# A change to a kernel

A Trainium2 kernel in Tile for eight cores. Each change is traced through the code before it is run; then its result is given, and at the end why.

## The inputs

From the reference program:

~~~python
D_MODEL = 1024
BATCH = 1
SEQ = 256
DEPTH = 2
N_A_LAYERS = DEPTH // 2
N_B_LAYERS = DEPTH - N_A_LAYERS
CONV_WIDTH = 3
FFN_HIDDEN = -(-8 * D_MODEL // (3 * 256)) * 256
N_HEADS = 16
N_KV_GROUPS = 4
HEADS_PER_GROUP = N_HEADS // N_KV_GROUPS
HEAD_DIM = 64
L_CMP = 32
D_CMP = 16
L_SLC = 64
N_SEL = 16
WINDOW = 512
CMP_HIDDEN = 256
Q_BLOCK = 64
N_KV_SETS = 6
RMS_EPS = 1e-5
NEG_INF = -1e30
FORCE_BONUS = 1e4
kernel_name = "yoco_shortconv_nsa_hybrid"
_drawn_inputs = setup_float32
def setup_float32(seed: int = 0) -> dict:
    key = jax.random.key(0)
    ks = jax.random.split(key, 24)
    def w(k, shape, fan_in):
        return jax.random.normal(k, shape, jnp.float32) * (fan_in ** -0.5)
    def gain(k, shape):
        return 1.0 + 0.02 * jax.random.normal(k, shape, jnp.float32)
    D, F = D_MODEL, FFN_HIDDEN
    kv_w = N_KV_GROUPS * HEAD_DIM
    qg_w = N_HEADS * HEAD_DIM + 3 * N_HEADS
    return {
        "x": jax.random.normal(ks[0], (BATCH, SEQ, D), jnp.float32),
        "a_norm": gain(ks[1], (N_A_LAYERS, D)),
        "a_w_in": w(ks[2], (N_A_LAYERS, D, 3 * D), D),
        "a_conv": w(ks[3], (N_A_LAYERS, CONV_WIDTH, D), CONV_WIDTH),
        "a_w_out": w(ks[4], (N_A_LAYERS, D, D), D),
        "kv_norm": gain(ks[5], (D,)),
        "w_kv": w(ks[6], (D, N_KV_SETS * kv_w), D),
        "cmp_pe_k": 0.02 * jax.random.normal(ks[7], (L_CMP, HEAD_DIM), jnp.float32),
        "cmp_w1_k": w(ks[8], (L_CMP * HEAD_DIM, CMP_HIDDEN), L_CMP * HEAD_DIM),
        "cmp_w2_k": w(ks[9], (CMP_HIDDEN, HEAD_DIM), CMP_HIDDEN),
        "cmp_pe_v": 0.02 * jax.random.normal(ks[10], (L_CMP, HEAD_DIM), jnp.float32),
        "cmp_w1_v": w(ks[11], (L_CMP * HEAD_DIM, CMP_HIDDEN), L_CMP * HEAD_DIM),
        "cmp_w2_v": w(ks[12], (CMP_HIDDEN, HEAD_DIM), CMP_HIDDEN),
        "b_norm": gain(ks[13], (N_B_LAYERS, D)),
        "b_w_qg": w(ks[14], (N_B_LAYERS, D, qg_w), D),
        "b_w_o": w(ks[15], (N_B_LAYERS, N_HEADS * HEAD_DIM, D), N_HEADS * HEAD_DIM),
        "f_norm": gain(ks[16], (DEPTH, D)),
        "f_w_gu": w(ks[17], (DEPTH, D, 2 * F), D),
        "f_w_down": w(ks[18], (DEPTH, F, D), F),
        "final_norm": gain(ks[19], (D,)),
    }
def setup_float32(seed=0):
    import zlib
    import numpy as np
    out = dict(_drawn_inputs(seed))
    spreads = {}
    factors = {'kv_norm': 8.0,
     'cmp_pe_k': 26.177,
     'cmp_pe_v': 64.0,
     'b_norm': 8.0,
     'f_norm': 3.616,
     'final_norm': 8.043}
    for name, (base, spread) in spreads.items():
        noise = np.random.default_rng([zlib.crc32(name.encode()), seed]).standard_normal(out[name].shape)
        drawn = base * np.exp(spread * noise) if base else spread * noise
        out[name] = __import__('jax').numpy.asarray(drawn.astype(out[name].dtype))
    for name, factor in factors.items():
        out[name] = (out[name] * factor).astype(out[name].dtype)
    return out
def setup_inputs():
    return {k: jnp.asarray(v).astype(jnp.bfloat16) for k, v in setup_float32(0).items()}
~~~

## The kernel

This version passes the check below. Parts that the changes do not touch are left out, as marked.

~~~python
import numpy as np
import ml_dtypes
from concourse import mybir
import concourse.bass as bass
F32 = mybir.dt.float32
F16 = mybir.dt.float16
BF = mybir.dt.bfloat16
I32 = mybir.dt.int32
AF = mybir.ActivationFunctionType
ALU = mybir.AluOpType
AX = mybir.AxisListType
ALL8 = ("core_a", "core_b", "hbm")
T = 128
FH = 352
def input_shard_spec():
    return {
        "a_conv": (None, None, ALL8),
        "a_w_out": (None, None, ALL8),
        "kv_norm": (ALL8,),
        "w_kv": (ALL8, None),
        "b_norm": (None, ALL8),
        "b_w_qg": (None, ALL8, None),
        "b_w_o": (None, None, ALL8),
        "f_norm": (None, ALL8),
        "f_w_down": (None, ALL8, None),
    }
def _consts(nc):
    eye = np.eye(128)
    c16 = np.zeros((128, 67), np.float16)
    c16[np.arange(128), 3 + 4 * (np.arange(128) % 16)] = 1
    mask = np.where(np.arange(128)[None, :] <= np.arange(128)[:, None], 0.0, -1e30)
    t = np.arange(256)
    vis = np.where((np.arange(15) * 16 + 31)[None, :] <= t[:, None], 0.0, -1e30)
    cm = vis.reshape(2, 128, 15).transpose(1, 0, 2).reshape(128, 30)
    rv = (np.arange(128) >= 31).astype(np.float64)[:, None]
    cbf = np.concatenate([mask, cm, rv], 1).astype(ml_dtypes.bfloat16)
    q = (np.arange(64)[:, None] // 4 == np.arange(64)[None, :] // 4).astype(np.float32)
    c32 = q.astype(np.float32)
    slopes = 2.0 ** (-8.0 * np.arange(1, 17) / 16)
    hi = slopes.astype(np.float16)
    lo = (slopes - hi.astype(np.float64)).astype(np.float16)
    qa = np.zeros((2, 8, 2, 256), np.float16)
    for c in range(8):
        for hd in range(2):
            qa[0, c, hd] = hi[2 * c + hd]
            qa[1, c, hd] = lo[2 * c + hd]
    pos = np.arange(256)
    cen = np.arange(15) * 16 + 15.5
    ka = np.concatenate([pos, pos, cen])[None].repeat(2, 0).astype(np.float16)
    return (nc.inline_tensor(eye.astype(ml_dtypes.bfloat16), name="k_eye"), nc.inline_tensor(c16, name="k_c16"), nc.inline_tensor(eye.astype(np.float16), name="k_id"),
            nc.inline_tensor(cbf, name="k_cbf"), nc.inline_tensor(c32, name="k_c32"),
            nc.inline_tensor(qa.reshape(2, 8, 512), name="k_qa"), nc.inline_tensor(ka, name="k_ka"))
def kernel(tc, ins, outs):
    nc = tc.nc
    V, S, G, PE, SY = nc.vector, nc.scalar, nc.gpsimd, nc.tensor, nc.sync
    out = outs[0]
    pid = nc.sync.partition_id()
    pidv = nc.vector.partition_id()
    deye, d16, did, dbf, d32, dqa, dka = _consts(nc)
    H = range(2)
    with tc.sbuf_pool(name="w", bufs=1) as wp, tc.sbuf_pool(name="wk", bufs=2) as wk, \
            tc.psum_pool(name="mm", bufs=5) as pm, tc.psum_pool(name="tp", bufs=2) as pt, \
            tc.psum_pool(name="wm", bufs=1) as pw, \
            tc.manual_schedule():
        def mm(name="mm"):
            return pm.tile([128, 512], F32, name=name, tag="mm")
        def tp(name="tp"):
            return pt.tile([128, 1024], F16, name=name, tag="tp")
        def sb(name, shape, dt=F16):
            return wp.tile(shape, dt, name=name)
        def tmp(name, shape, dt=F32):
            return wk.tile(shape, dt, name=name, tag=name)
        def bt(ap, shape):
            return ap.unsqueeze(len(ap.shape)).to_broadcast(shape)
        flight = []
        def dep(i, on):
            tc.add_manual_dep(i.ins, on.ins.name, mybir.DependencyInfo(
                mybir.DependencyClass.Sync, mybir.DependencyReason.DATA), reason="load window")
        def load(out_, in_, gated=True, after=None):
            i = SY.dma_start(out=out_, in_=in_)
            if after is not None:
                dep(i, after)
            if gated:
                if len(flight) >= 6:
                    tc.add_manual_dep(i.ins, flight[-6].ins.name, mybir.DependencyInfo(
                        mybir.DependencyClass.Sync, mybir.DependencyReason.DATA), reason="bounded queue")
                flight.append(i)
            return i
        xt = [sb(f"xt{h}", [128, 1024], BF) for h in H]
        eyeb = sb("eyeb", [128, 128], BF)
        ga8 = sb("ga8", [8, 128], BF)
        gst = sb("gst", [4, 128], BF)
        identbf = eyeb[:]
        SY.dma_start(out=xt[0][:], in_=ins["x"][0, 0:T, :])
        SY.dma_start(out=xt[1][:], in_=ins["x"][0, T:2 * T, :])
        S.dma_start(out=eyeb[:], in_=deye[:, :])
        S.dma_start(out=ga8[:], in_=ins["a_norm"][0].rearrange("(j p) -> j p", p=128))
        gcv = sb("gcv", [3, 128], BF)
        dumb = sb("dumb", [128, 512], BF)
        V.memset(dumb[:], 0.0)
        ones32 = sb("ones32", [128, 128], F32)
        V.memset(ones32[:], 1.0)
        onesb = sb("onesb", [128, 1], BF)
        V.memset(onesb[:], 1.0)
        kvr = sb("kvr", [128, 2, 8, 18])
        vt = [sb(f"vt{h}", [128, 2, 65]) for h in H]
        vc = sb("vc", [15, 65])
        for t in vt:
            G.memset(t[:, :, 64:65], 1.0)
        G.memset(vc[:, 64:65], 1.0)
        idle = pw.tile([128, 512], F32, name="idle")
        epst = sb("epst", [128, 1], F32)
        V.memset(epst[:], 1e-5)
        def preload(func):
            t = tmp("tbl", [128, 1])
            S.activation(out=t[:], in_=ones32[:, 0:1], func=func)
        preload(AF.Sqrt)
        def warm(n, cols=512):
            for _ in range(n):
                PE.matmul(idle[:, 0:cols], dumb[:, 0:128], dumb[:, 0:cols], start=True, stop=True)
        wview = ins["a_w_in"][0].rearrange("(k p) (t c) -> p k t c", p=128, t=3)
        win = [sb(f"win{t}", [128, 8, 128], BF) for t in range(3)]
        def load_win(t):
            for k in (0, 4):
                load(win[t][:, k:k + 4, :], wview[:, k:k + 4, t, bass.ds(pid * 128, 128)])
        load_win(1)
        load_win(2)
        G.dma_start(out=gcv[:], in_=ins["a_conv"][0])
        G.dma_start(out=gst[0:2, :], in_=ins["f_norm"][:, :])
        G.dma_start(out=gst[2:3, :], in_=ins["kv_norm"][:].unsqueeze(0))
        G.dma_start(out=gst[3:4, :], in_=ins["b_norm"][:, :])
        load_win(0)
        pe = [sb(f"pe{i}", [16, 128], BF) for i in range(2)]
        c16 = sb("c16", [128, 67])
        id16 = sb("id16", [128, 128])
        ident16 = id16[:]
        xown = sb("xown", [128, 2, 128], BF)
        wout = sb("wout", [128, 8, 128], BF)
        load(wout[:], ins["a_w_out"][0].rearrange("(p j) c -> p j c", j=8))
        wgu = [sb(f"wgu{l}", [128, 8, 2, FH], BF) for l in range(2)]
        wdn = [sb(f"wdn{l}", [128, 3, 1024], BF) for l in range(2)]
        def load_gu(l, which=range(8), after=None):
            gv = ins["f_w_gu"][l].rearrange("(k p) (t c) -> p k t c", p=128, t=2)
            for w in which:
                t, k0 = w // 4, 2 * (w % 4)
                load(wgu[l][:, k0:k0 + 2, t, :], gv[:, k0:k0 + 2, t, bass.ds(pid * FH, FH)], after=after)
        def load_dn(l, after=None):
            for k in range(2):
                load(wdn[l][:, k, :], ins["f_w_down"][l, 128 * k:128 * k + 128, :], after=after)
            load(wdn[l][0:96, 2, :], ins["f_w_down"][l, 256:352, :])
# ... lines 151 to 155 left out
        qT = sb("qT", [66, 2, 256])
        kT = sb("kT", [66, 2, 256])
        kcT = sb("kcT", [66, 15])
        w1 = [sb(f"w1{i}", [128, 16, 256], BF) for i in range(2)]
        w2 = [sb(f"w2{i}", [128, 2, 64], BF) for i in range(2)]
        wo = sb("wo", [128, 8, 128], BF)
        pmat = sb("pmat", [128, 1024])
        gfin = sb("gfin", [64, 256], BF)
        G.memset(pmat[:], 0.0)
        def load_mid(after):
            load(wkvr[:], ins["w_kv"].rearrange("p (t g d) -> p t g d", t=6, g=4), after=after)
            load_dn(0)
            load(wqgr[:], ins["b_w_qg"][0])
            for i, n in enumerate("kv"):
                load(pe[i][:], ins[f"cmp_pe_{n}"].rearrange("(a b) d -> a (b d)", b=2), False)
            for i, n in enumerate("kv"):
                load(w2[i][:], ins[f"cmp_w2_{n}"].rearrange("(k p) c -> p k c", p=128), False)
            load(qT[64:66, :, :].rearrange("p a b -> p (a b)"), dqa[:, bass.ds(pid, 1), :].rearrange("a o b -> a (o b)"), False)
            load(kT[64:66, :, :].rearrange("p a b -> p (a b)"), dka[:, 0:512], False)
            load(kcT[64:66, :], dka[:, 512:527], False)
            load(cbf[:], dbf[:, :])
        def load_w1(i, after, qs=range(4)):
            for q in qs:
                load(w1[i][:, 4 * q:4 * q + 4, :], ins[f"cmp_w1_{'kv'[i]}"][512 * q:512 * q + 512, :].rearrange("(k p) c -> p k c", p=128), after=after)
        def load_rest(after):
            load_w1(1, after)
            load(wo[:], ins["b_w_o"][0].rearrange("(p j) c -> p j c", j=8))
            load_gu(1)
        def load_last(after):
            load_dn(1, after)
            load(pmat[:, bass.ds(pid * 128, 128)], did[:, :], False)
            load(c16[:], d16[:, :])
            load(c32[:], d32[:, :], False)
            load(gfin[:], ins["final_norm"].rearrange("(j c) -> j c", j=4).unsqueeze(0).to_broadcast([16, 4, 256]), False)
        mask = cbf[:, 0:128]
        def rsqrt16(v, name):
# ... lines 192 to 200 left out
            return o, steps
        def run(*lists):
            for i in range(max(len(l) for l in lists)):
                for l in lists:
                    if i < len(l):
                        l[i]()
        bu_all = [sb(f"bu_all{h}", [128, 8, T]) for h in H]
        o_all = [sb(f"o_all{h}", [128, 8, T]) for h in H]
        hg_all = [[sb(f"hg_all{i}{h}", [128, 8, T]) for h in H] for i in range(3)]
        ss_all = [[sb(f"ss_all{i}{h}", [128, 8, 1], F32) for h in H] for i in range(3)]
        p_all = [sb(f"p_all{h}", [128, 8, T]) for h in H]
        f_cuts = (((0, 512), (512, 512)), ((0, 512), (512, 256), (768, 256)))
        f_all = [[sb(f"f_all{h}{i}", [128, n]) for i, (_, n) in enumerate(f_cuts[h])] for h in H]
        y_all = [[sb("y_all0", [64, 8, 256], BF)], [sb(f"y_all1{i}", [32, 8, 256], BF) for i in H]]
        wka = sb("wka", [128, 8, 256])
        wkq = sb("wkq", [128, 8, 128])
        wkv_ = sb("wkv_", [128, 8, 134])
        shared = [t[:] for t in (*bu_all, *o_all, *hg_all[0], *hg_all[1], *hg_all[2], *ss_all[0], *ss_all[1], *ss_all[2], *p_all, *f_all[0], *f_all[1], *y_all[0], *y_all[1], wka, wkq, wkv_)]
        with tc.collective(replica_groups=[list(range(8))], shared_outs=shared, sems=len(shared)) as cc:
            sems = iter(cc.sems)
            def send(dst, src, **kw):
                s = next(sems)
                inc = cc.remote_dma_broadcast_einops(dst, src, remote_sem=s, **kw)
                cc.wait_inc(s, inc, acquire=[dst])
            AG = "R p f -> S p R f"
            AGX = dict(repeat="R (q j) t -> S (R q) j t", sizes={"j": 8})
# ... lines 227 to 229 left out
            ss0 = sb("ss0", [128, 2], F32)
            gap = mm("gap").bitcast(BF)
            PE.transpose(gap[:, 0:8], ga8[:], eyeb[0:8, 0:8])
            PE.transpose(gap[:, 8:11], gcv[:], eyeb[0:3, 0:3])
            gA = sb("gA", [128, 8], F32)
            V.tensor_copy(out=gA[:], in_=gap[:, 0:8])
            gC = sb("gC", [128, 3], F32)
            V.tensor_copy(out=gC[:], in_=gap[:, 8:11])
            cvd = sb("cvd", [128, 3, 128], BF)
            for j in range(3):
                G.tensor_scalar(out=cvd[:, j, :], in0=identbf, scalar1=gC[:, j:j + 1], scalar2=None, op0=ALU.mult)
            xps = {}
            for h, ks, ps in ((0, range(4), tp("xpa")), (0, range(4, 8), tp("xpb")), (1, range(4), mm("xpc")), (1, range(4, 8), mm("xpd"))):
                ps = ps[:].bitcast(BF)
                for k in ks:
                    o = ps[:, (k - ks[0]) * 128:(k - ks[0] + 1) * 128]
# ... lines 246 to 268 left out
            pcv = [[mm("pcv0"), mm("pcv0")], [mm("pcv1")] * 2, None]
            def inproj(t, hs=H, ks=range(8)):
                for h in hs:
                    o = pcv[t][h][:, 0:T] if t == 0 else pcv[t][h][:, h * T:(h + 1) * T]
                    for k in ks:
                        PE.matmul(o, win[t][:, k, :], xT[h][k // 2][:, k % 2, :], start=k == 0, stop=k == 7)
            inproj(1)
            prr0 = tp("prr0").bitcast(F32)
            for h in H:
                PE.matmul(prr0[:, h * T:(h + 1) * T], r16[:, h:h + 1].to_broadcast([128, 128]), ident16, start=True, stop=True)
            rq0 = sb("rq0", [128, 256], F32)
            S.activation(out=rq0[:], in_=prr0[:, 0:256], func=AF.Square)
# ... lines 281 to 296 left out
            FG = [gT[:, 0:1], gT[:, 1:2]]
            GK, GB = gT[:, 2:3], gT[:, 3:4]
# ... lines 299 to 318 left out
            def part_ss(i, h, sq):
                pss = mm("pss")
                PE.matmul(pss[:, 0:1], sq[:], onesb[:], start=True, stop=True)
                return lambda: V.tensor_scalar_add(out=ssb[i][h][:], in0=pss[:, 0:1], scalar1=128 * 1e-5)
            def send_ss(i, h):
                send(ss_all[i][h][:], ssb[i][h][:], repeat=AG)
# ... lines 325 to 328 left out
            def out_proj(i, wt, all_, res, gain, nw):
# ... lines 330 to 346 left out
                if i == 0:
                    load_gu(0, (5, 6, 7), sq_[-1])
                    load_mid(e_)
                else:
                    load_last(sq_[-1])
            out_proj(0, wout, bu_all, lambda h: (xown[:, h, :], identbf), FG[0], 4)
            preload(AF.Tanh)
            KS = ((0, 128), (1, 128), (2, 96))
            def ffn(l, i, down, mid=None, then=None):
# ... lines 356 to 359 left out
                def gu(h, t, ks):
                    for k in ks:
                        m_ = PE.matmul((pg, pu)[t][h][:, 0:FH], hg_all[i][h][:, k, :], wgu[l][:, k, t, :], start=k == 0, stop=k == 7)
# ... lines 363 to 372 left out
                def turn(h):
# ... lines 374 to 377 left out
                    E = S.copy if h == 0 else V.tensor_copy
# ... lines 379 to 407 left out
            def evac2(dst, ps, h, hf):
                (V.tensor_copy if h == 1 and hf == 1 else S.copy)(out=dst, in_=ps)
            def down0(h, actT, between=None):
                part = tmp("part", [128, 8, T], F16)
                for hf in range(2):
# ... lines 413 to 434 left out
            wsv = sb("wsv", [128, 8, 134])
# ... lines 436 to 445 left out
            def scale_q():
                G.tensor_scalar_mul(out=wsv[:, :, 128:134], in0=wqgr[:, 1024:1072].rearrange("p (s c) -> p s c", s=8), scalar1=GB)
                V.tensor_scalar_mul(out=wsq[:], in0=wqgr[:, 0:1024].rearrange("p (s c) -> p s c", s=8), scalar1=GB)
            def put_pe():
                for i in range(2):
                    ps = tp("peps").bitcast(BF)
                    PE.transpose(ps[:, 0:16], pe[i][:], eyeb[0:16, 0:16])
                    V.tensor_copy(out=kvr[:, i, :, 16], in_=ps[:, 0:8])
                    V.tensor_copy(out=kvr[:, i, :, 17], in_=ps[:, 8:16])
            ffn(0, 0, down0, mid=scale_a, then=put_pe)
            warm(1)
            add_ss = [None] * 2
            bias = sb("bias", [128, 2, 2], F32)
            def total(h):
                ps = mm("psum")
                PE.matmul(ps[:, 0:T], ident16, hr[0][h][:], start=True, stop=False)
                for r in range(8):
                    PE.matmul(ps[:, 0:T], ident16, p_all[h][:, r, :], start=False, stop=r == 7)
                e_ = V.tensor_copy(out=hgs[1][h][:], in_=ps[:, 0:T])
                if h == 0:
                    load_w1(0, e_, (1,))
                send(hg_all[1][h][:], hgs[1][h][:], repeat=AG)
                return square(ps[:, 0:T])
            sqa = total(0)
            warm(2)
            sqb = total(1)
            load_w1(0, sq_[-1], (2, 3))
            add_ss[0] = part_ss(1, 0, sqa)
            add_ss[0]()
            send_ss(1, 0)
            pkv, pk_, pq_, pvv = mm("pkv"), mm("pk_"), mm("pq_"), mm("pvv")
            prr = tp("prr").bitcast(F32)
            def half(h):
                return slice(h * T, (h + 1) * T)
            def proj(j, h):
                x = hg_all[1][h]
                for k in range(8):
                    if j < 3:
                        w = (wka[:, k, 0:128], wka[:, k, 128:256], wkq[:, k, :])[j]
                        o = (pkv[:, half(h)], pk_[:, half(h)], pq_[:, half(h)])[j]
                        m_ = PE.matmul(o, w, x[:, k, :], start=k == 0, stop=k == 7)
                    else:
                        m_ = PE.matmul(pvv[:, 134 * h:134 * h + 134], x[:, k, :], wkv_[:, k, :], start=k == 0, stop=k == 7)
                return m_
            rb1 = sb("rb1", [128, 256], F32)
            rv, rvh, rv16 = sb("rv", [128, 2], F32), sb("rvh", [128, 2], F32), sb("rv16", [128, 2])
            def rstd_rows():
                for h in H:
                    PE.matmul(prr[:, h * T:(h + 1) * T], rv16[:, h:h + 1].to_broadcast([128, 128]), ident16, start=True, stop=True)
                S.copy(out=rb1[:], in_=prr[:, 0:256])
            def cells(ap, e):
                return ap.rearrange("p (n l e) -> p e l n", l=8, e=2)[:, e]
            vraw = sb("vraw", [128, 8, 16], F32)
            def evac_kr():
                for e in range(2):
                    o_ = V.tensor_mul(out=kvr[64 * e:64 * e + 64, 0, :, 0:16], in0=cells(pkv[0:64, 0:256], e), in1=cells(rb1[0:64, :], e))
                return o_
            def evac_vr():
                for e in range(2):
                    S.copy(out=vraw[64 * e:64 * e + 64, :, :], in_=cells(pkv[64:128, 0:256], e))
            def scale_vr():
                for e in range(2):
                    p = slice(64 * e, 64 * e + 64)
                    G.tensor_mul(out=kvr[p, 1, :, 0:16], in0=vraw[p], in1=cells(rb1[p, :], e))
            def evac_k():
                for b in range(2):
                    V.tensor_mul(out=kT[0:64, b, :], in0=pk_[64 * b:64 * b + 64, 0:256], in1=rb1[64 * b:64 * b + 64, :])
            def evac_q():
                for hd in range(2):
                    V.scalar_tensor_tensor(out=qT[0:64, hd, :], in0=pq_[64 * hd:64 * hd + 64, 0:256], scalar=0.125,
                                           in1=rb1[64 * hd:64 * hd + 64, :], op0=ALU.mult, op1=ALU.mult)
            gate = sb("gate", [128, 2, 6], F32)
            def evac_v(h):
                V.tensor_scalar_mul(out=vt[h][:, :, 0:64], in0=pvv[:, 134 * h:134 * h + 128].rearrange("p (a b) -> p a b", a=2), scalar1=rv[:, h:h + 1])
            def gates():
                for h in H:
                    S.activation(out=gate[:, h, :], in_=pvv[:, 134 * h + 128:134 * h + 134], func=AF.Tanh, scale=rvh[:, h:h + 1])
                G.tensor_scalar(out=gate[:], in0=gate[:], scalar1=0.5, scalar2=0.5, op0=ALU.mult, op1=ALU.add)
                G.tensor_mul(out=gate[:, 0, 0:6:3], in0=gate[:, 0, 0:6:3], in1=cbf[:, 158:159].to_broadcast([128, 2]))
            def bc(ap, n):
                return ap.unsqueeze(1).to_broadcast([ap.shape[0], n, ap.shape[1]])
            nm, P, PT, ET, po, so, pso = ([None] * 2 for _ in range(7))
            sc = [[], []]
            def masks(hd):
                sc[0].append(mm("s"))
                PE.matmul(sc[0][hd][:, 0:256].rearrange("p (u k) -> p u k", u=2), identbf, bc(mask, 2), start=True, stop=False)
            def scores(h, hd):
                if h == 0:
                    PE.matmul(sc[0][hd][:, 0:256], qT[:, hd, 0:T], kT[:, :, 0:T], start=False, stop=True)
                else:
                    s = mm("s")
                    PE.matmul(s[:], qT[:, hd, T:2 * T], kT[:, :, :], start=True, stop=False)
                    PE.matmul(s[:].rearrange("p (b k) -> p b k", b=2)[:, :, T:2 * T], identbf, bc(mask, 2), start=False, stop=True)
                    sc[1].append(s)
            def maxima(h, hd):
                if hd == 0:
                    nm[h] = sb(f"nm{h}", [128, 4], F32)
                    P[h] = sb(f"P{h}", [128, 4, 128 * (h + 1)])
                    ET[h] = sb(f"ET{h}", [128, 4, h + 1, T])
                V.tensor_reduce(out=nm[h][:, 2 * hd:2 * hd + 2], in_=sc[h][hd][:, 0:256 * (h + 1)].rearrange("p (u k) -> p u k", u=2), axis=AX.X, op=ALU.max, negate=True)
            def exps0(us):
                for u in us:
                    S.activation(out=P[0][:, u, :], in_=sc[0][u // 2][:, (u % 2) * T:(u % 2 + 1) * T], func=AF.Exp, bias=nm[0][:, u:u + 1])
            def exps1(u):
                S.activation(out=P[1][:, u, :], in_=sc[1][u // 2][:, (u % 2) * 256:(u % 2) * 256 + 256], func=AF.Exp, bias=nm[1][:, u:u + 1])
            def turnP(h, hd=0):
                ps = mm("PT").bitcast(F16)
                for i in range(4):
                    u, kt = (i, 0) if h == 0 else (2 * hd + i // 2, i % 2)
                    PE.transpose(ps[:, i * T:(i + 1) * T], P[h][:, u, kt * T:(kt + 1) * T], ident16)
                return ps
            def evacP(h, ps, hd=0):
                V.tensor_copy(out=ET[h][:, 2 * hd:2 * hd + (4 >> h), :, :].rearrange("p u k t -> p (u k t)"), in_=ps[:, 0:512])
            gv = gate[:].rearrange("p h (a b) -> p h a b", a=2)
            def pv_main(h):
                po[h] = mm("po")
                for hd in range(2):
                    for b in range(2):
                        o = 65 * (2 * hd + b)
                        for kt in range(h + 1):
                            PE.matmul(po[h][:, o:o + 65], ET[h][:, 2 * hd + b, kt, :], vt[kt][:, b, :], start=kt == 0, stop=kt == h)
            def weigh(h):
                w = tmp(f"w{h}", [128, 2, 2])
                pov = po[h][:, 0:260].rearrange("p (a b c) -> p a b c", a=2, b=2)
                return [lambda: V.reciprocal(out=w[:], in_=pov[:, :, :, 64]),
                        lambda: V.tensor_mul(out=w[:], in0=w[:], in1=gv[:, h, :, 1:3]),
                        lambda: V.tensor_mul(out=so[h][:, 1:3].rearrange("p b a d -> p a b d"), in0=pov[:, :, :, 0:64], in1=bt(w[:], [128, 2, 2, 64]))]
            def weigh_cmp():
                w = tmp("wc", [128, 2, 2])
                pov = poc[:, 0:260].rearrange("p (h a c) -> p h a c", h=2, a=2)
                return [lambda: V.reciprocal(out=w[:], in_=pov[:, :, :, 64]),
                        lambda: V.tensor_mul(out=w[:], in0=w[:], in1=gv[:, :, :, 0])] + \
                       [lambda h=h: V.tensor_mul(out=so[h][:, 0], in0=pov[:, h, :, 0:64], in1=bt(w[:, h], [128, 2, 64])) for h in H]
            def collect(h, bs):
                for b in bs:
                    PE.matmul(pso[h][:, 0:T], so[h][:, b, :, :].rearrange("p a d -> p (a d)"), ident16, start=b == 1, stop=b == 0)
            def hidden(i):
                ph = tp("ph").bitcast(F32)
                for c in range(2):
                    for l in range(16):
                        PE.matmul(ph[:, 32 * c:32 * c + 17], w1[i][:, l, c * 128:(c + 1) * 128], kvr[:, i, l % 8, l // 8:l // 8 + 17], start=l == 0, stop=l == 15)
                return ph[:, 0:64].rearrange("p (a b) -> p a b", a=2)
            hb = [sb(f"hb{i}", [128, 2, 15], F32) for i in range(2)]
            th = [sb(f"tht{i}", [128, 2, 15], F32) for i in range(2)]
            hidT = [sb(f"hidT{i}", [128, 2, 15]) for i in range(2)]
            def add_bias(i, ph):
                S.copy(out=bias[:, i, :], in_=ph[:, :, 16])
                V.tensor_add(out=hb[i][:], in0=ph[:, :, 0:15], in1=bt(bias[:, i, :], [128, 2, 15]))
                S.activation(out=th[i][:], in_=hb[i][:], func=AF.Tanh, scale=0.5)
            def silu2(i):
                V.scalar_tensor_tensor(out=hidT[i][:], in0=th[i][:], scalar=1.0, in1=hb[i][:], op0=ALU.add, op1=ALU.mult)
            warm(1)
            m_ = proj(1, 0)
            load_rest(m_)
            add_ss[1] = part_ss(1, 1, sqb)
            add_ss[1]()
            send_ss(1, 1)
# ... lines 603 to 608 left out
            with nc.allow_low_precision(reason="one rounding to the activations' format"):
                V.reciprocal(out=rv16[:], in_=sdv[:])
            V.reciprocal(out=rv[:], in_=sdv[:])
            proj(0, 1)
            rstd_rows()
            preload(AF.Exp)
            kr_ = evac_kr()
            g_ = G.tensor_scalar_mul(out=rvh[:], in0=rv[:], scalar1=0.5)
            dep(g_, kr_)
            send(wkv_[:], wsv[:], rearrange=A2A)
            proj(1, 1)
            proj(2, 1)
            evac_vr()
            scale_vr()
            masks(0)
            ph = hidden(0)
            masks(1)
            evac_k()
            evac_q()
            add_bias(0, ph)
            scores(0, 0)
            scores(0, 1)
            scores(1, 0)
            scores(1, 1)
            maxima(0, 0)
            maxima(0, 1)
            silu2(0)
            pk = tp("pk").bitcast(F32)
            for c in range(2):
                PE.matmul(pk[0:64, 0:15], w2[0][:, c, :], hidT[0][:, c, :], start=c == 0, stop=c == 1)
            maxima(1, 0)
            exps0(range(4))
            S.activation(out=kcT[0:64, :], in_=pk[0:64, 0:15], func=AF.Copy, scale=0.5)
            maxima(1, 1)
            psc = pk[:, 64:124]
            for h in H:
                for hd in range(2):
                    PE.matmul(psc[:, 15 * (2 * h + hd):15 * (2 * h + hd) + 15], qT[:, hd, half(h)], kcT[:], start=h == 0 and hd == 0, stop=False)
                PE.matmul(psc[:, 30 * h:30 * h + 30].rearrange("p (a b) -> p a b", a=2), identbf, bc(cbf[:, 128 + 15 * h:143 + 15 * h], 2), start=False, stop=h == 1)
            pt0 = turnP(0)
            ph = hidden(1)
            exps1(0)
            exps1(1)
            nmc = sb("nmc", [128, 4], F32)
            cs = sb("cs", [128, 60], F32)
            V.tensor_reduce(out=nmc[:], in_=psc.rearrange("p (u k) -> p u k", u=4), axis=AX.X, op=ALU.max, negate=True)
            V.tensor_add(out=cs[:].rearrange("p (u k) -> p u k", u=4), in0=psc.rearrange("p (u k) -> p u k", u=4), in1=bt(nmc[:], [128, 4, 15]))
            evacP(0, pt0)
            Pc = sb("Pc", [128, 60])
            exps1(2)
            S.activation(out=Pc[:], in_=cs[:], func=AF.Exp)
            exps1(3)
            S.copy(out=bias[:, 1, :], in_=ph[:, :, 16])
            pt1 = turnP(1, 0)
            V.tensor_add(out=hb[1][:], in0=ph[:, :, 0:15], in1=bt(bias[:, 1, :], [128, 2, 15]))
            S.activation(out=th[1][:], in_=hb[1][:], func=AF.Tanh, scale=0.5)
            evacP(1, pt1, 0)
            proj(3, 0)
            pt2 = turnP(1, 1)
            silu2(1)
            evac_v(0)
            ptc = mm("ptc").bitcast(F16)
            for u in range(4):
                PE.transpose(ptc[0:15, u * T:(u + 1) * T], Pc[:, 15 * u:15 * u + 15], ident16)
            ETc = sb("ETc", [15, 512])
            S.copy(out=ETc[:], in_=ptc[0:15, 0:512])
            evacP(1, pt2, 1)
            proj(3, 1)
            evac_v(1)
            gates()
            for h in H:
                so[h] = sb(f"so{h}", [128, 3, 2, 64])
            pv_main(0)
            pvc = pk[:, 128:192]
            for c in range(2):
                PE.matmul(pvc[0:15, :], hidT[1][:, c, :], w2[1][:, c, :], start=c == 0, stop=c == 1)
            S.activation(out=vc[:, 0:64], in_=pvc[0:15, :], func=AF.Copy, scale=0.5)
            pv_main(1)
            poc = mm("poc")
            for h in H:
                for hd in range(2):
                    o = 65 * (2 * h + hd)
                    PE.matmul(poc[:, o:o + 65], ETc[:, (2 * h + hd) * T:(2 * h + hd + 1) * T], vc[:], start=True, stop=True)
            run(weigh(0), weigh(1), weigh_cmp())
            warm(3)
            for h in H:
                pso[h] = tp("pso").bitcast(F32)
                collect(h, (1, 2, 0))
                ob = sb(f"ob{h}", [128, T])
# ... lines 698 to 701 left out
            def down1(h, actT, between=None):
                for i, (o, w) in enumerate(f_cuts[h]):
                    part = sb(f"partf{h}{i}", [128, w])
                    pd = mm("pdf")
                    PE.matmul(pd[:, 0:w], hr[2][h][:], pmat[:, o:o + w], start=True, stop=False)
                    for k, n in KS:
                        PE.matmul(pd[:, 0:w], actT[h][0:n, k, :], wdn[1][0:n, k, o:o + w], start=False, stop=k == 2)
                    (V.tensor_copy if h == 1 and i == 1 else S.copy)(out=part[:], in_=pd[:, 0:w])
                    if i == 0 and between:
                        between()
                    send(f_all[h][i][:], part[:], rearrange="R (S q) c -> S (R q) c", sizes={"q": 16})
            ffn(1, 2, down1)
            pfs, yg, ssf = [], [], []
            def final_sum(h, js):
                for j in js:
                    for (o, n), f in zip(f_cuts[h], f_all[h]):
                        if o <= 256 * j < o + n:
                            PE.matmul(pfs[h][0:64, 0:256], c16[:, 3 - j:67 - j], f[:, 256 * j - o:256 * j - o + 256], start=j == 0, stop=j == 3)
            def final_sq(h):
                sqf = tmp("sqf", [64, 256])
                ssf.append(tmp("ssf", [64, 1]))
                S.activation(out=sqf[:], in_=pfs[h][0:64, 0:256], func=AF.Square, accum_out=ssf[h][:, 0:1])
                yg.append(tmp("yg", [64, 256]))
                V.tensor_mul(out=yg[h][:], in0=pfs[h][0:64, 0:256], in1=gfin[:])
# ... lines 726 to 750 left out
~~~

## The check

Each version is built for the chip and then run in the instruction-level simulator with its race detector on. The run must end, and the outputs must be finite and agree with the reference within bounds. A version can fail by a data race, a semaphore race, a deadlock, NaN or inf, wrong values, a read of memory that it has not written, or a refusal by the build. The simulator fills memory that was never written with NaN and refuses most reads of bytes that still belong to an earlier tile. Tile gives a tile its slot at its first write; tiles of one tag take their slots in the order in which the code first writes them, while other ready work may be reordered; a deadlock over slots is found when the kernel is built. The race detector takes semaphore waits and drains, with what follows from them, as order. Queue order serves between TensorE's matmuls and transposes, except in the row-tile case below; on another engine it does not order a compute instruction's write after an earlier compute instruction's read, whatever the distance. It also counts as data races, when nothing orders them, two engines on one PSUM bank and 32-partition quadrant, reads included; two matmuls from different row tiles of one tiling mode into one bank and quadrant; and two Pool instructions in which different Q7 cores both read or both write the same 16 partitions, the cores being counted from each operand's start partition. A wait on an engine's compute instruction covers its earlier compute instructions. Most reads of SBUF or PSUM bytes last written under another tensor's name are refused, padding included.

## Change 1, to the kernel above

~~~diff
--- before.py
+++ after.py
@@ -18,6 +18,10 @@
         "a_w_out": (None, None, ALL8),
         "kv_norm": (ALL8,),
         "w_kv": (ALL8, None),
+        "cmp_pe_k": ("hbm", None),
+        "cmp_pe_v": ("hbm", None),
+        "cmp_w1_k": ("hbm", None),
+        "cmp_w1_v": ("hbm", None),
         "b_norm": (None, ALL8),
         "b_w_qg": (None, ALL8, None),
         "b_w_o": (None, None, ALL8),
@@ -26,8 +30,10 @@
     }
 def _consts(nc):
     eye = np.eye(128)
-    c16 = np.zeros((128, 67), np.float16)
-    c16[np.arange(128), 3 + 4 * (np.arange(128) % 16)] = 1
+    c16 = np.zeros((128, 195), np.float16)
+    p = np.arange(128)
+    c16[p, 3 + 4 * (p % 16)] = 1
+    c16[p, 67 + 64 * (p // 16 % 2) + 4 * (p % 16) + p // 32] = 1
     mask = np.where(np.arange(128)[None, :] <= np.arange(128)[:, None], 0.0, -1e30)
     t = np.arange(256)
     vis = np.where((np.arange(15) * 16 + 31)[None, :] <= t[:, None], 0.0, -1e30)
@@ -47,7 +53,7 @@
     pos = np.arange(256)
     cen = np.arange(15) * 16 + 15.5
     ka = np.concatenate([pos, pos, cen])[None].repeat(2, 0).astype(np.float16)
-    return (nc.inline_tensor(eye.astype(ml_dtypes.bfloat16), name="k_eye"), nc.inline_tensor(c16, name="k_c16"), nc.inline_tensor(eye.astype(np.float16), name="k_id"),
+    return (nc.inline_tensor(eye.astype(ml_dtypes.bfloat16), name="k_eye"), nc.inline_tensor(c16, name="k_c16"),
             nc.inline_tensor(cbf, name="k_cbf"), nc.inline_tensor(c32, name="k_c32"),
             nc.inline_tensor(qa.reshape(2, 8, 512), name="k_qa"), nc.inline_tensor(ka, name="k_ka"))
 def kernel(tc, ins, outs):
@@ -56,7 +62,8 @@
     out = outs[0]
     pid = nc.sync.partition_id()
     pidv = nc.vector.partition_id()
-    deye, d16, did, dbf, d32, dqa, dka = _consts(nc)
+    shv, shg, pair = (pidv % 2) * 16, (nc.gpsimd.partition_id() % 2) * 16, (pidv // 2) * 2
+    deye, d16, dbf, d32, dqa, dka = _consts(nc)
     H = range(2)
     with tc.sbuf_pool(name="w", bufs=1) as wp, tc.sbuf_pool(name="wk", bufs=2) as wk, \
             tc.psum_pool(name="mm", bufs=5) as pm, tc.psum_pool(name="tp", bufs=2) as pt, \
@@ -92,9 +99,9 @@
         gst = sb("gst", [4, 128], BF)
         identbf = eyeb[:]
         SY.dma_start(out=xt[0][:], in_=ins["x"][0, 0:T, :])
-        SY.dma_start(out=xt[1][:], in_=ins["x"][0, T:2 * T, :])
         S.dma_start(out=eyeb[:], in_=deye[:, :])
-        S.dma_start(out=ga8[:], in_=ins["a_norm"][0].rearrange("(j p) -> j p", p=128))
+        G.dma_start(out=ga8[:], in_=ins["a_norm"][0].rearrange("(j p) -> j p", p=128))
+        S.dma_start(out=xt[1][:], in_=ins["x"][0, T:2 * T, :])
         gcv = sb("gcv", [3, 128], BF)
         dumb = sb("dumb", [128, 512], BF)
         V.memset(dumb[:], 0.0)
@@ -102,7 +109,7 @@
         V.memset(ones32[:], 1.0)
         onesb = sb("onesb", [128, 1], BF)
         V.memset(onesb[:], 1.0)
-        kvr = sb("kvr", [128, 2, 8, 18])
+        kvr = sb("kvr", [128, 2, 8, 16])
         vt = [sb(f"vt{h}", [128, 2, 65]) for h in H]
         vc = sb("vc", [15, 65])
         for t in vt:
@@ -130,8 +137,8 @@
         G.dma_start(out=gst[2:3, :], in_=ins["kv_norm"][:].unsqueeze(0))
         G.dma_start(out=gst[3:4, :], in_=ins["b_norm"][:, :])
         load_win(0)
-        pe = [sb(f"pe{i}", [16, 128], BF) for i in range(2)]
-        c16 = sb("c16", [128, 67])
+        pe = [sb(f"pe{i}", [8, 128], BF) for i in range(2)]
+        c16 = sb("c16", [128, 195])
         id16 = sb("id16", [128, 128])
         ident16 = id16[:]
         xown = sb("xown", [128, 2, 128], BF)
@@ -156,12 +163,10 @@
         qT = sb("qT", [66, 2, 256])
         kT = sb("kT", [66, 2, 256])
         kcT = sb("kcT", [66, 15])
-        w1 = [sb(f"w1{i}", [128, 16, 256], BF) for i in range(2)]
+        w1 = [sb(f"w1{i}", [128, 8, 256], BF) for i in range(2)]
         w2 = [sb(f"w2{i}", [128, 2, 64], BF) for i in range(2)]
         wo = sb("wo", [128, 8, 128], BF)
-        pmat = sb("pmat", [128, 1024])
         gfin = sb("gfin", [64, 256], BF)
-        G.memset(pmat[:], 0.0)
         def load_mid(after):
             load(wkvr[:], ins["w_kv"].rearrange("p (t g d) -> p t g d", t=6, g=4), after=after)
             load_dn(0)
@@ -178,12 +183,11 @@
             for q in qs:
                 load(w1[i][:, 4 * q:4 * q + 4, :], ins[f"cmp_w1_{'kv'[i]}"][512 * q:512 * q + 512, :].rearrange("(k p) c -> p k c", p=128), after=after)
         def load_rest(after):
-            load_w1(1, after)
-            load(wo[:], ins["b_w_o"][0].rearrange("(p j) c -> p j c", j=8))
-            load_gu(1)
+            load(wo[:], ins["b_w_o"][0].rearrange("(p j) c -> p j c", j=8), after=after)
+            load_gu(1, range(6), after)
         def load_last(after):
+            load_gu(1, (6, 7), after)
             load_dn(1, after)
-            load(pmat[:, bass.ds(pid * 128, 128)], did[:, :], False)
             load(c16[:], d16[:, :])
             load(c32[:], d32[:, :], False)
             load(gfin[:], ins["final_norm"].rearrange("(j c) -> j c", j=4).unsqueeze(0).to_broadcast([16, 4, 256]), False)
@@ -211,11 +215,13 @@
         p_all = [sb(f"p_all{h}", [128, 8, T]) for h in H]
         f_cuts = (((0, 512), (512, 512)), ((0, 512), (512, 256), (768, 256)))
         f_all = [[sb(f"f_all{h}{i}", [128, n]) for i, (_, n) in enumerate(f_cuts[h])] for h in H]
+        f_res = [sb(f"f_res{h}", [128, T]) for h in H]
+        hp_all = [sb(f"hp_all{i}", [128, 8, 32]) for i in H]
         y_all = [[sb("y_all0", [64, 8, 256], BF)], [sb(f"y_all1{i}", [32, 8, 256], BF) for i in H]]
         wka = sb("wka", [128, 8, 256])
         wkq = sb("wkq", [128, 8, 128])
         wkv_ = sb("wkv_", [128, 8, 134])
-        shared = [t[:] for t in (*bu_all, *o_all, *hg_all[0], *hg_all[1], *hg_all[2], *ss_all[0], *ss_all[1], *ss_all[2], *p_all, *f_all[0], *f_all[1], *y_all[0], *y_all[1], wka, wkq, wkv_)]
+        shared = [t[:] for t in (*bu_all, *o_all, *hg_all[0], *hg_all[1], *hg_all[2], *ss_all[0], *ss_all[1], *ss_all[2], *p_all, *f_all[0], *f_all[1], *f_res, *hp_all, *y_all[0], *y_all[1], wka, wkq, wkv_)]
         with tc.collective(replica_groups=[list(range(8))], shared_outs=shared, sems=len(shared)) as cc:
             sems = iter(cc.sems)
             def send(dst, src, **kw):
@@ -230,14 +236,8 @@
             ss0 = sb("ss0", [128, 2], F32)
             gap = mm("gap").bitcast(BF)
             PE.transpose(gap[:, 0:8], ga8[:], eyeb[0:8, 0:8])
-            PE.transpose(gap[:, 8:11], gcv[:], eyeb[0:3, 0:3])
             gA = sb("gA", [128, 8], F32)
             V.tensor_copy(out=gA[:], in_=gap[:, 0:8])
-            gC = sb("gC", [128, 3], F32)
-            V.tensor_copy(out=gC[:], in_=gap[:, 8:11])
-            cvd = sb("cvd", [128, 3, 128], BF)
-            for j in range(3):
-                G.tensor_scalar(out=cvd[:, j, :], in0=identbf, scalar1=gC[:, j:j + 1], scalar2=None, op0=ALU.mult)
             xps = {}
             for h, ks, ps in ((0, range(4), tp("xpa")), (0, range(4, 8), tp("xpb")), (1, range(4), mm("xpc")), (1, range(4, 8), mm("xpd"))):
                 ps = ps[:].bitcast(BF)
@@ -273,6 +273,13 @@
                     for k in ks:
                         PE.matmul(o, win[t][:, k, :], xT[h][k // 2][:, k % 2, :], start=k == 0, stop=k == 7)
             inproj(1)
+            gcp = mm("gcp").bitcast(BF)
+            PE.transpose(gcp[:, 0:3], gcv[:], eyeb[0:3, 0:3])
+            gC = sb("gC", [128, 3], F32)
+            V.tensor_copy(out=gC[:], in_=gcp[:, 0:3])
+            cvd = sb("cvd", [128, 3, 128], BF)
+            for j in range(3):
+                G.tensor_scalar(out=cvd[:, j, :], in0=identbf, scalar1=gC[:, j:j + 1], scalar2=None, op0=ALU.mult)
             prr0 = tp("prr0").bitcast(F32)
             for h in H:
                 PE.matmul(prr0[:, h * T:(h + 1) * T], r16[:, h:h + 1].to_broadcast([128, 128]), ident16, start=True, stop=True)
@@ -349,6 +356,12 @@
                     load_mid(e_)
                 else:
                     load_last(sq_[-1])
+                    for h in H:
+                        ps = tp("hT")
+                        PE.transpose(ps[:, 0:T], hr[2][h][:], ident16)
+                        hT = sb(f"hT{h}", [128, T])
+                        S.copy(out=hT[:], in_=ps[:, 0:T])
+                        send(f_res[h][:], hT[:], rearrange="R (S q) c -> S (R q) c", sizes={"q": 16})
             out_proj(0, wout, bu_all, lambda h: (xown[:, h, :], identbf), FG[0], 4)
             preload(AF.Tanh)
             KS = ((0, 128), (1, 128), (2, 96))
@@ -449,13 +462,11 @@
             def put_pe():
                 for i in range(2):
                     ps = tp("peps").bitcast(BF)
-                    PE.transpose(ps[:, 0:16], pe[i][:], eyeb[0:16, 0:16])
-                    V.tensor_copy(out=kvr[:, i, :, 16], in_=ps[:, 0:8])
-                    V.tensor_copy(out=kvr[:, i, :, 17], in_=ps[:, 8:16])
+                    PE.transpose(ps[:, 0:8], pe[i][:], eyeb[0:8, 0:8])
+                    V.tensor_copy(out=kvr[:, i, :, 15], in_=ps[:, 0:8])
             ffn(0, 0, down0, mid=scale_a, then=put_pe)
             warm(1)
             add_ss = [None] * 2
-            bias = sb("bias", [128, 2, 2], F32)
             def total(h):
                 ps = mm("psum")
                 PE.matmul(ps[:, 0:T], ident16, hr[0][h][:], start=True, stop=False)
@@ -469,7 +480,7 @@
             sqa = total(0)
             warm(2)
             sqb = total(1)
-            load_w1(0, sq_[-1], (2, 3))
+            load_w1(1, sq_[-1], (0, 1))
             add_ss[0] = part_ss(1, 0, sqa)
             add_ss[0]()
             send_ss(1, 0)
@@ -495,18 +506,11 @@
                 S.copy(out=rb1[:], in_=prr[:, 0:256])
             def cells(ap, e):
                 return ap.rearrange("p (n l e) -> p e l n", l=8, e=2)[:, e]
-            vraw = sb("vraw", [128, 8, 16], F32)
-            def evac_kr():
+            def evac_r(i):
+                E, o = ((V, shv), (G, shg))[i]
                 for e in range(2):
-                    o_ = V.tensor_mul(out=kvr[64 * e:64 * e + 64, 0, :, 0:16], in0=cells(pkv[0:64, 0:256], e), in1=cells(rb1[0:64, :], e))
-                return o_
-            def evac_vr():
-                for e in range(2):
-                    S.copy(out=vraw[64 * e:64 * e + 64, :, :], in_=cells(pkv[64:128, 0:256], e))
-            def scale_vr():
-                for e in range(2):
-                    p = slice(64 * e, 64 * e + 64)
-                    G.tensor_mul(out=kvr[p, 1, :, 0:16], in0=vraw[p], in1=cells(rb1[p, :], e))
+                    p = slice(64 * i, 64 * i + 64)
+                    E.tensor_mul(out=kvr[64 * e:64 * e + 64, i, :, 0:15], in0=cells(pkv[p, bass.ds(o, 240)], e), in1=cells(rb1[p, bass.ds(o, 240)], e))
             def evac_k():
                 for b in range(2):
                     V.tensor_mul(out=kT[0:64, b, :], in0=pk_[64 * b:64 * b + 64, 0:256], in1=rb1[64 * b:64 * b + 64, :])
@@ -579,24 +583,28 @@
             def collect(h, bs):
                 for b in bs:
                     PE.matmul(pso[h][:, 0:T], so[h][:, b, :, :].rearrange("p a d -> p (a d)"), ident16, start=b == 1, stop=b == 0)
+            hp = [sb(f"hp{i}", [128, 32]) for i in range(2)]
+            hs = [sb(f"hs{i}", [128, 32], F32) for i in range(2)]
+            hb = [sb(f"hb{i}", [128, 2, 15], F32) for i in range(2)]
+            th = [sb(f"tht{i}", [128, 2, 15], F32) for i in range(2)]
+            hidT = [sb(f"hidT{i}", [128, 2, 15]) for i in range(2)]
             def hidden(i):
                 ph = tp("ph").bitcast(F32)
                 for c in range(2):
-                    for l in range(16):
-                        PE.matmul(ph[:, 32 * c:32 * c + 17], w1[i][:, l, c * 128:(c + 1) * 128], kvr[:, i, l % 8, l // 8:l // 8 + 17], start=l == 0, stop=l == 15)
-                return ph[:, 0:64].rearrange("p (a b) -> p a b", a=2)
-            hb = [sb(f"hb{i}", [128, 2, 15], F32) for i in range(2)]
-            th = [sb(f"tht{i}", [128, 2, 15], F32) for i in range(2)]
-            hidT = [sb(f"hidT{i}", [128, 2, 15]) for i in range(2)]
-            def add_bias(i, ph):
-                S.copy(out=bias[:, i, :], in_=ph[:, :, 16])
-                V.tensor_add(out=hb[i][:], in0=ph[:, :, 0:15], in1=bt(bias[:, i, :], [128, 2, 15]))
+                    for l in range(8):
+                        PE.matmul(ph[:, 16 * c:16 * c + 16], w1[i][:, l, c * 128:(c + 1) * 128], kvr[:, i, l, :], start=l == 0, stop=l == 7)
+                o_ = (V.tensor_copy, S.copy)[i](out=hp[i][:], in_=ph[:, 0:32])
+                send(hp_all[i][:], hp[i][:], repeat=AG)
+                return o_
+            def add_bias(i):
+                V.tensor_add(out=hs[i][:].unsqueeze(1), in0=hp_all[i][:, bass.ds(pair, 1), :], in1=hp_all[i][:, bass.ds(pair + 1, 1), :])
+                h_ = hs[i][:].rearrange("p (c n) -> p c n", c=2)
+                V.tensor_add(out=hb[i][:], in0=h_[:, :, 0:15], in1=bt(h_[:, :, 15], [128, 2, 15]))
                 S.activation(out=th[i][:], in_=hb[i][:], func=AF.Tanh, scale=0.5)
             def silu2(i):
                 V.scalar_tensor_tensor(out=hidT[i][:], in0=th[i][:], scalar=1.0, in1=hb[i][:], op0=ALU.add, op1=ALU.mult)
             warm(1)
             m_ = proj(1, 0)
-            load_rest(m_)
             add_ss[1] = part_ss(1, 1, sqb)
             add_ss[1]()
             send_ss(1, 1)
@@ -609,28 +617,27 @@
             with nc.allow_low_precision(reason="one rounding to the activations' format"):
                 V.reciprocal(out=rv16[:], in_=sdv[:])
             V.reciprocal(out=rv[:], in_=sdv[:])
+            G.tensor_scalar_mul(out=rvh[:], in0=rv[:], scalar1=0.5)
+            send(wkv_[:], wsv[:], rearrange=A2A)
             proj(0, 1)
             rstd_rows()
             preload(AF.Exp)
-            kr_ = evac_kr()
-            g_ = G.tensor_scalar_mul(out=rvh[:], in0=rv[:], scalar1=0.5)
-            dep(g_, kr_)
-            send(wkv_[:], wsv[:], rearrange=A2A)
+            evac_r(0)
+            evac_r(1)
             proj(1, 1)
             proj(2, 1)
-            evac_vr()
-            scale_vr()
             masks(0)
-            ph = hidden(0)
+            evac_k()
+            hidden(0)
             masks(1)
-            evac_k()
             evac_q()
-            add_bias(0, ph)
             scores(0, 0)
             scores(0, 1)
+            load_rest(hidden(1))
             scores(1, 0)
             scores(1, 1)
             maxima(0, 0)
+            add_bias(0)
             maxima(0, 1)
             silu2(0)
             pk = tp("pk").bitcast(F32)
@@ -639,57 +646,56 @@
             maxima(1, 0)
             exps0(range(4))
             S.activation(out=kcT[0:64, :], in_=pk[0:64, 0:15], func=AF.Copy, scale=0.5)
+            proj(3, 0)
             maxima(1, 1)
             psc = pk[:, 64:124]
             for h in H:
                 for hd in range(2):
                     PE.matmul(psc[:, 15 * (2 * h + hd):15 * (2 * h + hd) + 15], qT[:, hd, half(h)], kcT[:], start=h == 0 and hd == 0, stop=False)
                 PE.matmul(psc[:, 30 * h:30 * h + 30].rearrange("p (a b) -> p a b", a=2), identbf, bc(cbf[:, 128 + 15 * h:143 + 15 * h], 2), start=False, stop=h == 1)
+            proj(3, 1)
             pt0 = turnP(0)
-            ph = hidden(1)
             exps1(0)
+            add_bias(1)
             exps1(1)
             nmc = sb("nmc", [128, 4], F32)
             cs = sb("cs", [128, 60], F32)
             V.tensor_reduce(out=nmc[:], in_=psc.rearrange("p (u k) -> p u k", u=4), axis=AX.X, op=ALU.max, negate=True)
             V.tensor_add(out=cs[:].rearrange("p (u k) -> p u k", u=4), in0=psc.rearrange("p (u k) -> p u k", u=4), in1=bt(nmc[:], [128, 4, 15]))
             evacP(0, pt0)
+            silu2(1)
+            evac_v(0)
             Pc = sb("Pc", [128, 60])
             exps1(2)
             S.activation(out=Pc[:], in_=cs[:], func=AF.Exp)
             exps1(3)
-            S.copy(out=bias[:, 1, :], in_=ph[:, :, 16])
+            pvc = pk[:, 128:192]
+            for c in range(2):
+                PE.matmul(pvc[0:15, :], hidT[1][:, c, :], w2[1][:, c, :], start=c == 0, stop=c == 1)
             pt1 = turnP(1, 0)
-            V.tensor_add(out=hb[1][:], in0=ph[:, :, 0:15], in1=bt(bias[:, 1, :], [128, 2, 15]))
-            S.activation(out=th[1][:], in_=hb[1][:], func=AF.Tanh, scale=0.5)
             evacP(1, pt1, 0)
-            proj(3, 0)
-            pt2 = turnP(1, 1)
-            silu2(1)
-            evac_v(0)
             ptc = mm("ptc").bitcast(F16)
             for u in range(4):
                 PE.transpose(ptc[0:15, u * T:(u + 1) * T], Pc[:, 15 * u:15 * u + 15], ident16)
+            gates()
+            S.activation(out=vc[:, 0:64], in_=pvc[0:15, :], func=AF.Copy, scale=0.5)
             ETc = sb("ETc", [15, 512])
             S.copy(out=ETc[:], in_=ptc[0:15, 0:512])
-            evacP(1, pt2, 1)
-            proj(3, 1)
             evac_v(1)
-            gates()
             for h in H:
                 so[h] = sb(f"so{h}", [128, 3, 2, 64])
             pv_main(0)
-            pvc = pk[:, 128:192]
-            for c in range(2):
-                PE.matmul(pvc[0:15, :], hidT[1][:, c, :], w2[1][:, c, :], start=c == 0, stop=c == 1)
-            S.activation(out=vc[:, 0:64], in_=pvc[0:15, :], func=AF.Copy, scale=0.5)
-            pv_main(1)
+            pt2 = turnP(1, 1)
+            evacP(1, pt2, 1)
             poc = mm("poc")
             for h in H:
                 for hd in range(2):
                     o = 65 * (2 * h + hd)
                     PE.matmul(poc[:, o:o + 65], ETc[:, (2 * h + hd) * T:(2 * h + hd + 1) * T], vc[:], start=True, stop=True)
-            run(weigh(0), weigh(1), weigh_cmp())
+            pv_main(1)
+            run(weigh(0))
+            a, b = weigh(1), weigh_cmp()
+            run((b[0], a[0], b[1], a[1], b[2], a[2], b[3]))
             warm(3)
             for h in H:
                 pso[h] = tp("pso").bitcast(F32)
@@ -703,9 +709,8 @@
                 for i, (o, w) in enumerate(f_cuts[h]):
                     part = sb(f"partf{h}{i}", [128, w])
                     pd = mm("pdf")
-                    PE.matmul(pd[:, 0:w], hr[2][h][:], pmat[:, o:o + w], start=True, stop=False)
                     for k, n in KS:
-                        PE.matmul(pd[:, 0:w], actT[h][0:n, k, :], wdn[1][0:n, k, o:o + w], start=False, stop=k == 2)
+                        PE.matmul(pd[:, 0:w], actT[h][0:n, k, :], wdn[1][0:n, k, o:o + w], start=k == 0, stop=k == 2)
                     (V.tensor_copy if h == 1 and i == 1 else S.copy)(out=part[:], in_=pd[:, 0:w])
                     if i == 0 and between:
                         between()
@@ -713,10 +718,12 @@
             ffn(1, 2, down1)
             pfs, yg, ssf = [], [], []
             def final_sum(h, js):
+                for e in H if js[0] == 0 else ():
+                    PE.matmul(pfs[h][0:64, e * T:(e + 1) * T], c16[:, 67 + 64 * e:131 + 64 * e], f_res[h][:], start=e == 0, stop=False)
                 for j in js:
                     for (o, n), f in zip(f_cuts[h], f_all[h]):
                         if o <= 256 * j < o + n:
-                            PE.matmul(pfs[h][0:64, 0:256], c16[:, 3 - j:67 - j], f[:, 256 * j - o:256 * j - o + 256], start=j == 0, stop=j == 3)
+                            PE.matmul(pfs[h][0:64, 0:256], c16[:, 3 - j:67 - j], f[:, 256 * j - o:256 * j - o + 256], start=False, stop=j == 3)
             def final_sq(h):
                 sqf = tmp("sqf", [64, 256])
                 ssf.append(tmp("ssf", [64, 1]))
~~~

### Trace

1. The diff, in order.
   - `input_shard_spec`: `cmp_pe_*` and `cmp_w1_*` are split in two over "hbm".
   - `_consts`: `c16` grows to 195 columns and `k_id` goes.
   - `kernel` head: `shv`, `shg` and `pair` are made from partition ids.
   - Loads: `xt[1]` moves to the S queue and `ga8` to the G queue.
   - Tiles: `kvr` goes 18→16, `pe` 16→8 rows, `w1` 16→8 slabs, and `pmat` is removed.
   - `load_rest` and `load_last` are reordered.
   - Shared tiles `f_res` (2) and `hp_all` (2) are added.
   - The `gcv` transpose moves after `inproj(1)` into `mm("gcp")`.
   - `out_proj` for i=2 transposes `hr[2]` into `tp("hT")` and sends it.
   - `put_pe` writes column 15.
   - `evac_r(i)` replaces `evac_kr`, `evac_vr`, `scale_vr` and `vraw`.
   - `hidden` computes a partial and sends it; `add_bias` sums two partials.
   - The attention part is reordered.
   - `down1` loses its residual matmul; `final_sum` gains two over `f_res`.

2. Do the shards fit the new loads? `cmp_w1_k` has 32·64 = 2048 rows, or 1024 per core. `load_w1` takes 512 rows per q, so q = 0 and 1 cover it, filling slabs 0–3 and 4–7 of the `[128, 8, 256]` tile. The printed calls are `load_w1(0, e_, (1,))` and `load_w1(1, sq_[-1], (0, 1))`; the call for i=0, q=0 is not printed and was already needed before the change. `cmp_pe_k` has 32 rows, 16 per core, and "(a b) d -> a (b d)" with b=2 gives 8×128, which is the new `pe` shape. All in bounds.

3. Do the new constants match? For row p = 16R+q, column `67 + 64*(R%2) + 4*q + R//2` is set. The largest is 67+64+60+3 = 194, inside 195. Slice e is `67+64e:131+64e`. Core R owns features 128R..128R+127, i.e. quarter j = R//2 and half e = R%2, at output row 4q+j. That agrees with `gfin` and with the old `3 - j` slices, whose column 4q+j comes from `3 + 4*(p % 16)`.

4. Accumulation in `final_sum`: e=0 writes columns 0:128 with start=True and clears the bank's bits over rows 0–63. e=1 writes 128:256 with start=False; the bits are clear, so by the Trainium skill's PSUM page it overwrites. Then j=0..3 add over 0:256 with start=False, stop at j=3. The group is sound provided js starts with 0 first, which the omitted calls decide.

5. Semaphores: `sems=len(shared)` rises by 4. The added sends are two for `f_res` and two for `hp_all` (`hidden(0)`, `hidden(1)`). Each send takes its own `next(sems)` and waits through `cc.wait_inc`, so no two new sends share one.

6. `f_res` contents: `hr[2][h]` is features × tokens in 16-bit form, since it was formerly multiplied as a stationary operand with the F16 `pmat`. `PE.transpose(ps[:, 0:T], ...)` gives tokens × features, and splitting partitions into (S q) with q=16 delivers 16 tokens to each core. Rows land at (R q), as step 3 assumed. `id16` lost no visible source: the `did` load filled only `pmat`, and whatever fills `id16` lies in an omitted part.

7. `kvr`: is every column written before `hidden`? `put_pe` writes index 15 and `evac_r` writes 0:15, on partitions 0–63 and 64–127 for e=0 and 1. The window is `bass.ds(o, 240)` with o = 0 or 16, ending at 240 or 256, inside the 256 used. "(n l e)" with l=8, e=2 gives n=15. Block n plus shift 16 is the second half of compression window n, matching the second shard's weights. Shapes match.

8. Which engine runs those writes? The lines are `E, o = ((V, shv), (G, shg))[i]` and `E.tensor_mul(out=kvr[...], in0=cells(pkv[p, bass.ds(o, 240)], e), in1=cells(rb1[p, bass.ds(o, 240)], e))`.
   - For i=0, E is V: one PSUM input and one SBUF input, which is legal.
   - For i=1, E is `nc.gpsimd`, p is 64..127, and in0 is a view of `pkv`.
   Where does `pkv` live? `pkv, pk_, pq_, pvv = mm("pkv"), ...`, and `mm` returns `pm.tile([128, 512], F32, ...)` from `tc.psum_pool(name="mm", bufs=5)`. It is PSUM.

9. Could something rename or copy `pkv` in between? The removed code had `S.copy(out=vraw[...], in_=cells(pkv[64:128, ...], e))`, and then G read `vraw`, an SBUF tile. The diff deletes `vraw` and both functions, and adds no staging tile. `evac_r(1)` is called plainly after `evac_r(0)`. `cells` only rearranges an access pattern. So a Pool instruction has a PSUM operand, twice (e=0 and e=1). The Trainium skill's PSUM page states that GpSimd has no PSUM port and that any such operation fails the back end's verifier. The engine is explicit, so no engine choice can move it. This is a refusal on every schedule.

10. `hidden` and `add_bias`: with 8 slabs, `ph` gets 16c..16c+15, 32 columns in all. `hp` is copied by V for i=0 and by S for i=1, legal readers of PSUM. `hp_all` is `[128, 8, 32]`; `pair` is 0, 2, 4 or 6 and pair+1 at most 7. Both inputs start at partition 0, so no quadrant mismatch. Column 15 is the position term; both halves of it are summed and added. Correct.

11. Slots of tag "mm" (5): `pkv`, `pk_`, `pq_`, `pvv` and s0 fill them. s1 takes `pkv`'s after `evac_r`; the next two take `pk_`'s and `pq_`'s after `evac_k` and `evac_q`, both written earlier. `pt0` needs s0's release by `maxima(0,0)` and `exps0`, both earlier. `pt1`, `ptc` and `po` follow releases by the exps. Tag "tp" (2): `prr`, `ph`, `ph`, `pk`; each third one waits for a copy already written. No cycle shows.

12. Removed waits: `dep(g_, kr_)` held the `rvh` multiply behind `evac_kr`, whose data it does not read; `rvh` reads `rv`, a tracked tile. `gates` now comes after both `proj(3, …)` calls, whose outputs in `pvv` it reads; `cbf` is loaded by `load_mid`. Nothing is lost there.

13. Forecast: the index arithmetic, shards, accumulation and semaphores close. The certain fault is the GpSimd `tensor_mul` in `evac_r(1)` with in0 in PSUM, which is met while the kernel is built, before any run-time ordering or value matters. The build is expected to refuse the kernel.

Verdict before the run: the build refuses it (chance of passing: 3 in 100).

### Result

The version was refused by the build.

~~~text
ValueError: I-753 (InstTensorTensor): ins[0], tensor 'pkv_678', is in PSUM, which the Pool engine (nc.gpsimd) cannot read or write, and the compiler refuses it. Issue this instruction on nc.vector or nc.scalar, or give it a tensor in SBUF
~~~

## Trying a fix

Steps 8 and 9 found this fault: I-753's ins[0] 'pkv_678' is in0 of the Pool multiply that `evac_r(1)` issues. The repair can give that multiply an engine able to read PSUM; Vector already has `shv`, so no staging tile is needed.

~~~diff
--- before.py
+++ after.py
@@ -63,5 +63,5 @@
     pid = nc.sync.partition_id()
     pidv = nc.vector.partition_id()
-    shv, shg, pair = (pidv % 2) * 16, (nc.gpsimd.partition_id() % 2) * 16, (pidv // 2) * 2
+    shv, pair = (pidv % 2) * 16, (pidv // 2) * 2
     deye, d16, dbf, d32, dqa, dka = _consts(nc)
     H = range(2)
@@ -508,5 +508,5 @@
                 return ap.rearrange("p (n l e) -> p e l n", l=8, e=2)[:, e]
             def evac_r(i):
-                E, o = ((V, shv), (G, shg))[i]
+                E, o = V, shv
                 for e in range(2):
                     p = slice(64 * i, 64 * i + 64)
~~~

Both raw-cell multiplies now run on Vector with one PSUM input and one SBUF input, and with the offset held by that same engine. No tile, slot or semaphore is added, and no other printed Pool instruction reads PSUM. The risk is a second fault behind the refusal: the exchanges of `hp_all` and `f_res`, the register-held slices, or left-out calls of `final_sum`. The printed arithmetic closes, so passing is more likely than not. Chance of passing: 77 in 100.

The patched version passed the check.

The run confirms that both multiplies are accepted on Vector and that the left-out lines hold no second fault which the check finds; the patched version was not run on a chip. The patch cures the fault. It gives up the split between Vector and Pool: the `evac_r(1)` multiplies now stand in Vector's queue before `evac_k`. Staging `pkv` through an SBUF tile, as the removed `evac_vr` did, would let Pool keep them.

## Why change 1 failed

The deciding rule is also on the Trainium skill's PSUM page: GpSimd neither reads nor writes PSUM. Before the change, `evac_vr` had the scalar engine copy `pkv[64:128, 0:256]` into the SBUF tile `vraw`, and in `scale_vr` G read only `vraw` and `rb1`. `evac_r(0)` runs on V and was legal all along.

On a chip. The build refuses this version, so no program exists and nothing reaches a chip.

The trace in hindsight. Steps 8 and 9 decided it: they traced `pkv` to the PSUM pool and found no staging tile left. Step 11 is false in its count of tag "mm". It lets `pvv` hold one of the five slots from the `mm("pvv")` call on, but a tile gets its slot at its first write, and `pvv` is first written by `proj(3, 0)`, after `scores(1, 1)`. So `masks(1)` need not wait for `pkv`'s slot: `pkv`, `pk_`, `pq_` and s0 hold only four. The slots of `pkv`, `pk_` and `pq_` serve the two score tiles of half 1 and `pvv`. When `pt0` is first written, the five slots hold `pvv`, s0 and s1 of half 0, and two of half 1, so its need for a release by the maxima and `exps0` is stated rightly. The later tiles can take slots released by the exps or by the copies in `evacP`. The patched version keeps that order of first writes and builds, so it has no deadlock over slots.

To carry over. When a change merges per-engine copies into one helper that selects its engine by index, resolve every operand's pool for each engine chosen: a GpSimd arm must have none of its inputs or outputs in PSUM, and a deleted staging copy out of PSUM is the first place to look.
